# A change to a kernel

A Trainium2 kernel in Tile. Each change is traced through the code before it is run; then its result is given, and at the end why.

## The inputs

From the reference program:

~~~python
D_MODEL = 1024
BATCH = 1
SEQ = 512
DEPTH = 1
GRID_W = 64
CTX_LEN = 256
RET_HEADS = 4
RET_DK = 128
RET_DV = 128
RET_CHUNK = 128
GLA_HEADS = 4
GLA_DK = 64
GLA_DV = 128
GLA_RANK = 16
GLA_TAU = 16.0
GLA_CHUNK = 64
RET_WIDTH = RET_HEADS * RET_DV
GLA_WIDTH = GLA_HEADS * GLA_DV
D_MIX = RET_WIDTH + GLA_WIDTH
D_FF = 2816
N_MOD = 9
ROPE_BASE = 10000.0
EPS = 1e-6
IN_WIDTHS = (RET_HEADS * RET_DK, RET_HEADS * RET_DK, RET_WIDTH, RET_WIDTH,
             GLA_HEADS * GLA_DK, GLA_HEADS * GLA_DK, GLA_WIDTH, GLA_WIDTH, GLA_RANK, GLA_RANK)
IN_COLS = sum(IN_WIDTHS)
IN_SPLITS = tuple(int(v) for v in np.cumsum(IN_WIDTHS)[:-1])
N_ATTN_HEADS = 8
HEAD_DIM = 64
ATTN_WIDTH = N_ATTN_HEADS * HEAD_DIM
N_RG_BLOCKS = 8
RG_WIDTH = 512
RG_BLOCK = RG_WIDTH // N_RG_BLOCKS
MIX_WIDTH = ATTN_WIDTH + RG_WIDTH
IN_COLS_2 = 3 * ATTN_WIDTH + 2 * RG_WIDTH
DILATED_PATTERNS = ((128, 1), (512, 4), (2048, 16))
BAND_BLOCK = 64
ROPE_THETA = 10000.0
CONV_WIDTH = 4
RG_C = 8.0
def setup_inputs(seed=0):
    out = dict(first_inputs(seed))
    for name, value in second_inputs(seed + 1).items():
        if name != "x":
            out[name + "_2"] = value
    return out
def setup_inputs(seed=0):
    import zlib
    import numpy as np
    out = dict(_drawn_inputs(seed))
    spreads = {}
    factors = {'norm1_w': 5.843,
     'ret_norm_w': 6.61,
     'gla_norm_w': 6.976,
     'norm3_w': 6.271,
     'rg_a_b_2': 8.0,
     'rg_x_b_2': 8.0,
     'norm_cross_g_2': 8.0,
     'norm_mem_g_2': 6.988,
     'norm_mlp_g_2': 5.491}
    for name, (base, spread) in spreads.items():
        noise = np.random.default_rng([zlib.crc32(name.encode()), seed]).standard_normal(out[name].shape)
        drawn = base * np.exp(spread * noise) if base else spread * noise
        out[name] = jnp.asarray(drawn.astype(out[name].dtype))
    for name, factor in factors.items():
        out[name] = (out[name] * factor).astype(out[name].dtype)
    return out
~~~

## The kernel

This version passes the check below. Parts that the changes do not touch are left out, as marked.

~~~python
import heapq
import math
from contextlib import ExitStack
import numpy as np
import concourse.bass as bass
import concourse.tile as tile
from concourse import mybir
from concourse.masks import make_identity
from concourse._compat import with_exitstack
F32 = mybir.dt.float32
F32R = mybir.dt.float32r
I32 = mybir.dt.int32
U8 = mybir.dt.uint8
AF = mybir.ActivationFunctionType
ALU = mybir.AluOpType
P = 128
D = 1024
NK = D // P
NL = 512
NC = 256
DFF = 2816
NF = DFF // P
DFF2 = 4096
EPS = 1e-6
FFN1_GROUPS = (6, 6, 5, 5)
FFN2_GROUPS = (8, 7, 7)
MLP_GROUPS = (8, 8, 8, 8)
SLOTS = 60
WBUFS = 5
TAIL = 3
LEAD = 2
ALONE = 6
FIRST = 7
GROWN = 3
MOST = {"as": 2, "at": 2, "gl": 2, "gs": 4, "gx": 2, "rs": 2, "cs": 2, "ctp": 2, "rgr": 2, "rgi": 2}
LOOK = 12
LEVELS = (1, 2, 4, 8, 16, 32)
VEC = {}
_n = 0
for _name, _w in (
    ("norm1_w", 8), ("norm2_w", 8), ("norm3_w", 8), ("final_norm_w", 8),
    ("norm_mix_g_2", 8), ("norm_cross_g_2", 8), ("norm_mem_g_2", 8), ("norm_mlp_g_2", 8),
    ("norm_final_g_2", 8), ("ada_b", 72), ("ret_norm_w", 4), ("gla_norm_w", 4),
    ("gla_gate_b_f", 2), ("gla_gate_b_b", 2), ("conv_w_2", 16), ("conv_b_2", 4),
    ("rg_a_b_2", 8), ("rg_x_b_2", 8), ("rg_lambda_2", 8), ("ret_decay", 8),
# ... lines 46 to 48 left out
NVEC = _n
class View:
    def __init__(self, tile_, steps, shape, parts):
        self.tile, self.steps, self.shape, self.parts = tile_, steps, shape, parts
    def _with(self, step, probe):
        return View(self.tile, self.steps + (step,), probe.shape, self.parts)
    def _probe(self):
        return np.broadcast_to(np.int8(0), self.shape)
    def __getitem__(self, key):
        return self._with(lambda ap: ap[key], self._probe()[key])
    def rearrange(self, pattern, **sizes):
        inner = pattern.split("->")[1].replace("(", " ( ").replace(")", " ) ").split()
        n, known = self.shape[1], [sizes.get(x) for x in inner[1:]]
        rest = n // int(np.prod([x for x in known if x]))
        shape = (self.shape[0],) + tuple(x or rest for x in known)
        return self._with(lambda ap: ap.rearrange(pattern, **sizes), np.broadcast_to(np.int8(0), shape))
    def unsqueeze(self, axis):
        return self._with(lambda ap: ap.unsqueeze(axis), np.expand_dims(self._probe(), axis))
    def to_broadcast(self, shape):
        return self._with(lambda ap: ap.to_broadcast(shape), np.broadcast_to(np.int8(0), shape))
    def bitcast(self, dtype):
        return self._with(lambda ap: ap.bitcast(dtype), self._probe())
    def real(self):
        ap = self.tile.handle()
        for f in self.steps:
            ap = f(ap)
        return ap
class Planned(View):
    STRETCH = 256
    def __init__(self, make, key, dtype, shape):
        n = max(1, shape[1] // self.STRETCH) if len(shape) == 2 and key[0] != "pp" else 1
        super().__init__(self, (), tuple(shape), tuple(range(n)))
        self.make, self.key, self.dtype, self.got = make, key, dtype, None
        self.keys = (key,)
        self.writer, self.readers = [None] * n, [[] for _ in range(n)]
        self.first = self.last = None
        self.left = 0
    def __getitem__(self, key):
        v = super().__getitem__(key)
        if len(self.parts) > 1 and isinstance(key, tuple) and len(key) == 2 and isinstance(key[1], slice):
            at = range(self.shape[1])[key[1]]
            lo, hi = min(at[0], at[-1]), max(at[0], at[-1])
            v.parts = tuple(p for p in self.parts if lo < (p + 1) * self.STRETCH and hi >= p * self.STRETCH)
        return v
    def handle(self):
        if self.got is None:
            self.got = self.make()
        return self.got
class Engine:
    def __init__(self, plan, name, engine):
        self._plan, self._name, self._engine = plan, name, engine
    def __getattr__(self, method):
        def call(*args, **kwargs):
            self._plan.add(self._name, self._engine, method, args, kwargs)
        return call
TABLES = {
# ... lines 105 to 107 left out
class Plan:
    HOP = 130
    HOPS = {("PE", "ACT"): 190, ("PE", "DVE"): 190, ("DVE", "PE"): 250, ("ACT", "PE"): 250}
    CHAIN = 130
    SWITCH = 1300
    PATIENCE = 6000
    YIELD = 0.3
    TURN = 100
    STAY = 3000
    def __init__(self, tc):
        self.tc, self.ops, self.caps, self.warm, self.mark = tc, [], {}, False, 0
    def engine(self, name, engine):
        return Engine(self, name, engine)
    def tile(self, pool, shape, dtype, tag, name, bufs, spare=0, kind=None, most=0):
        self.caps[(pool.name, tag)] = bufs - spare
        t = Planned(lambda: pool.tile(shape, dtype, tag=tag, name=name, bufs=bufs), (pool.name, tag), dtype, shape)
        if most:
            t.keys += (("kind", kind),)
            self.caps[t.keys[1]] = most
        return t
# ... lines 128 to 147 left out
        tiles = {x.tile for x in ins + outs}
# ... lines 149 to 162 left out
        def cols(x):
            return int(np.prod(x.shape[1:]))
# ... lines 165 to 198 left out
        for _ in range(n):
# ... lines 200 to 220 left out
    def issue(self):
        ops, n = self.ops, len(self.ops)
        waiting = [len(o[5]) for o in ops]
        after = [[] for _ in ops]
# ... lines 225 to 350 left out
        for i in order:
# ... lines 352 to 357 left out
            for other in behind:
                self.tc.add_manual_dep(
# ... lines 360 to 362 left out
    WINDOW = 3000
@with_exitstack
def tile_two_blocks(ctx: ExitStack, tc: tile.TileContext, a: dict, out: bass.AP, dbg=None):
# ... lines 366 to 368 left out
    V, S_, G, T = (plan.engine(x, y) for x, y in (("DVE", nc.vector), ("ACT", nc.scalar), ("POOL", nc.gpsimd), ("PE", nc.tensor)))
    sync = plan.engine("SP", nc.sync)
    cp = ctx.enter_context(tc.tile_pool(name="cp", bufs=1))
    wp = ctx.enter_context(tc.tile_pool(name="wp", bufs=2))
    sp = ctx.enter_context(tc.tile_pool(name="sp", bufs=SLOTS))
    tp = ctx.enter_context(tc.tile_pool(name="tp", bufs=2))
    pp = ctx.enter_context(tc.tile_pool(name="pp", bufs=8, space=bass.MemoryType.PSUM))
    counter = [0]
    def fresh(base):
        counter[0] += 1
        return f"{base}_{counter[0]}"
    def slot(base="s"):
        return plan.tile(sp, [P, 512], F32, "s", fresh(base), SLOTS)
    def slotr(base="r"):
        return plan.tile(sp, [P, 512], F32R, "s", fresh(base), SLOTS)
    def pair(x, by=V):
        hi, lo = slotr("hi"), slotr("lo")
        split(hi, lo, x, by)
        return hi, lo
    def bank(base="p"):
        return plan.tile(pp, [P, 512], F32, "ps", fresh(base), 8, 0, base, MOST.get(base, 0))
    def wide4(base="w4"):
        return plan.tile(tp, [P, 1024], F32, "w4", fresh(base), 4)
    def small(cols, base="c", dt=F32):
        return plan.tile(cp, [P, cols], dt, fresh("t_" + base), fresh(base), 1)
    def dump(name, ap):
        if name in dbg:
            sync.dma_start(dbg[name], ap)
# ... lines 397 to 402 left out
    sync.dma_start(vec, a["vecs"])
    def col(name, i=0, n=1):
        o, w = VEC[name]
        return vec[:, o + i : o + i + n]
    def wraw(ap, cols):
        raw = plan.tile(wp, [P, 1024], F32, "wr", fresh("wr"), 6)
        sync.dma_start(raw[:, :cols], ap)
        return raw
    def wload(ap, cols=1024, by=V):
        raw = wraw(ap, cols)
        hi = plan.tile(wp, [P, 1024], F32R, "wh", fresh("wh"), WBUFS)
        lo = plan.tile(wp, [P, 1024], F32R, "wl", fresh("wl"), WBUFS)
        split(hi[:, :cols], lo[:, :cols], raw[:, :cols], by)
        return hi, lo
    def split(dst_hi, dst_lo, src, by=V):
        S_.activation(dst_hi, src, AF.Copy)
        by.tensor_tensor(dst_lo, src, dst_hi.bitcast(F32), op=ALU.subtract)
    def product(dst, x, y, start=True, stop=True):
        T.matmul(dst, x[0], y[0], start=start, stop=False)
        T.matmul(dst, x[0], y[1], start=False, stop=False)
        T.matmul(dst, x[1], y[0], start=False, stop=stop)
    def gemm(outs, lhs, rhs):
        n = len(lhs)
        for k in range(n):
            for s, o in enumerate(outs):
                T.matmul(o, lhs[k][0], rhs[s][k][0], start=(k == 0), stop=False)
                T.matmul(o, lhs[k][0], rhs[s][k][1], start=False, stop=False)
        for k in range(n):
            for s, o in enumerate(outs):
                T.matmul(o, lhs[k][1], rhs[s][k][0], start=False, stop=(k == n - 1))
    def wcols(w, n=NK, width=P):
        return [(w[0][:, k * width : (k + 1) * width], w[1][:, k * width : (k + 1) * width]) for k in range(n)]
    def wwide(ap):
        return wcols(wload(ap[:, :1024]), 4, 256) + wcols(wload(ap[:, 1024:]), 4, 256)
    def wspare(ap, width=P):
        raw, parts = wraw(ap, 1024), []
        for i in range(2):
            two = slotr("sh"), slotr("sl")
            split(*two, raw[:, 512 * i : 512 * i + 512])
            parts += wcols(two, 512 // width, width)
        return parts
    def sumsq(parts, add=True, base="ss", by=V):
        n = parts[0][0].shape[-1]
        terms = []
        for i, (x, sc) in enumerate(parts):
            q = slot(base)[:, :n]
            S_.activation(q, x, AF.Square, scale=sc)
            if add and terms and i + 1 < len(parts):
                by.tensor_tensor(terms[0], terms[0], q, op=ALU.add)
            else:
                terms.append(q)
        return terms
    def colsum(terms, dst):
        n = terms[0].shape[-1] // P
        for t in range(n):
            for i, q in enumerate(terms):
                T.matmul(dst[:, t : t + 1], q[:, t * P : (t + 1) * P], ones, start=(i == 0), stop=(i == len(terms) - 1))
    def rsqrt(m, cols):
        y = plan.tile(tp, [P, 32], F32, "rs_y", fresh("rsy"), 2)[:, :cols]
        t = plan.tile(tp, [P, 32], F32, "rs_t", fresh("rst"), 2)[:, :cols]
        V.tensor_scalar(y.bitcast(I32), m.bitcast(I32), 1, None, op0=ALU.logical_shift_right)
        V.tensor_scalar(y.bitcast(I32), y.bitcast(I32), -1, 0x5F3759DF, op0=ALU.mult, op1=ALU.add)
        for _ in range(3):
            V.tensor_mul(t, y, y)
            V.scalar_tensor_tensor(t, t, -0.5, m, op0=ALU.mult, op1=ALU.mult)
            V.scalar_tensor_tensor(y, t, 1.5, y, op0=ALU.add, op1=ALU.mult)
        return y
    def mean_eps(src, cols, scale):
        m = plan.tile(tp, [P, 32], F32, "rs_m", fresh("rsm"), 2)[:, :cols]
        V.tensor_scalar(m, src, scale, EPS, op0=ALU.mult, op1=ALU.add)
        return m
    def spread(y, n, dst):
        for t in range(n):
            T.matmul(dst[:, t * P : (t + 1) * P], y[:, t : t + 1].to_broadcast([P, P]), ident, start=True, stop=True)
    def rstd(views, by=V):
        n = views[0].shape[-1]
        st = bank("st")
        colsum(sumsq([(x, 1.0) for x in views], by=by), st)
        return rsqrt(mean_eps(st[:, : n // P], n // P, 1.0 / D), n // P)
    def rms_rstd(views, by=V):
        n = views[0].shape[-1]
        rb = bank("rb")
        spread(rstd(views, by), n // P, rb)
        return rb[:, :n]
    def factors(y, *scales):
        rb = bank("rb")
        spread(y, 4, rb)
        made = [slot("fac") for _ in scales]
        for t, sc in zip(made, scales):
            S_.activation(t, rb, AF.Copy, scale=sc)
        return made
    class Stream:
        def __init__(self, n, x):
            self.n, self.x, self.h = n, x, None
        def room(self):
            if self.n == 512:
                self.h = [(slotr("hh"), slotr("hl")) for _ in range(NK)]
            else:
                two = [slotr("h2") for _ in range(NK)]
                self.h = [(t[:, :NC], t[:, NC:]) for t in two]
    def cutp(pairs, a, b):
        if b - a == pairs[0][0].shape[-1]:
            return pairs
        return [(hi[:, a:b], lo[:, a:b]) for hi, lo in pairs]
    def fill(st, a, b, rb, gain, shift):
        for k in range(NK):
            h = slot("h")[:, : b - a]
            V.scalar_tensor_tensor(h, st.x[k][:, a:b], gain(k), rb, op0=ALU.mult, op1=ALU.mult)
            ((hi, lo),) = cutp([st.h[k]], a, b)
            S_.activation(hi, h, AF.Identity, bias=shift(k))
            V.scalar_tensor_tensor(lo, h, shift(k), hi.bitcast(F32), op0=ALU.add, op1=ALU.subtract)
    def renorm(gain, shift):
        def f(span):
            st, a, b = span
            if st.h is None or span[1] == 0:
                st.room()
            fill(st, a, b, rms_rstd([x[:, a:b] for x in st.x]), gain(st), shift(st))
        return f
    def carry(gain):
        def f(o):
            if o == 0:
                lat.room()
            hi, lo = lat.h[o]
            S_.activation(hi, lat.x[o], AF.Copy, scale=gain(o))
            V.scalar_tensor_tensor(lo, lat.x[o], gain(o), hi.bitcast(F32), op0=ALU.mult, op1=ALU.subtract)
        return f
    def tok_major(w, h, t, po):
        gemm([po], [(hh[:, t * P : (t + 1) * P], ll[:, t * P : (t + 1) * P]) for hh, ll in h], [w])
    def gemm_span(lhs, span, pairs):
        st, a, b = span
        po = bank()[:, : b - a]
        gemm([po], lhs, [cutp(pairs, a, b)])
        return po
    def project(lhs, pairs_of, update, streams, after=None, each=None, first=0):
# ... lines 537 to 551 left out
    def spans_of(streams):
        lat = streams[0]
        return [(lat, 0, 256), (lat, 256, 512), *((st, 0, st.n) for st in streams[1:])]
    def load(n, name, ap):
        per = 512 // n
        t = [slot(name) for _ in range(NK // per)]
        for k, x in enumerate(t):
            sync.dma_start(x, ap[:, per * k : per * k + per])
        return Stream(n, [t[k // per][:, (k % per) * n : (k % per + 1) * n] for k in range(NK)])
    mod = [[[small(1, "mod") for _ in range(NK)] for _ in range(2)] for c in range(2)]
    mod += [[small(NK, "mod") for _ in range(2 if c < 5 else 1)] for c in range(2, 9)]
    def ada(c, sets):
        junk = wide4("junk")
        for j in range(NK):
            w = wraw(a["ada_w"][c, j], 1024)
            for s in sets:
                V.tensor_tensor_reduce(junk, w, cond[s], 1.0, col("ada_b", NK * c + j), ALU.mult, ALU.add,
                                       accum_out=mod[c][s][:, j : j + 1])
            yield
    def ada_first(c, s, k, junk):
        w = wraw(a["ada_w"][c, k], 1024)
        V.tensor_tensor_reduce(junk, w, cond[s], 1.0, col("ada_b", NK * c + k), ALU.mult, ALU.add,
                               accum_out=mod[c][s][k])
    def gain_of(name, c, s):
        t = small(8, "gain")
        V.tensor_scalar(t, mod[c][s], 1.0, None, op0=ALU.add)
        V.tensor_mul(t, t, col(name, 0, 8))
        return lambda k: t[:, k : k + 1]
    def shift_of(c, s):
        return lambda k: mod[c][s][:, k : k + 1]
    def half_gate(c, s):
        t = small(8, "gate")
        V.tensor_scalar(t, mod[c][s], 0.5, None, op0=ALU.mult)
        return lambda k: t[:, k : k + 1]
    dp = ctx.enter_context(tc.tile_pool(name="dp", bufs=1, space=bass.MemoryType.DRAM))
    md = plan.tile(dp, [P, 4, NL], F32, "md", "md", 1)
    def memory():
        mem.room()
        for k in range(NK):
            hi, lo = mem.h[k]
            gain = col("norm_mem_g_2", k)
            S_.activation(hi, mem.x[k], AF.Copy, scale=gain)
            V.scalar_tensor_tensor(lo, mem.x[k], gain, hi.bitcast(F32), op0=ALU.mult, op1=ALU.subtract)
        ck2 = [slot("ck") for _ in range(2)]
        for u in range(4):
            po = bank()[:, :NC]
            gemm([po], wspare(a["w_ck"][u]), [mem.h])
            if u == 0:
                y = rstd(mem.x)
                rb, memf = bank("rb"), slot("fac")
                spread(y, 2, rb)
                S_.activation(memf[:, :NC], rb[:, :NC], AF.Copy)
            V.tensor_mul(ck2[u // 2][:, (u % 2) * NC : (u % 2 + 1) * NC], po, memf[:, :NC])
            yield
        cv = [slot("cv") for _ in range(2)]
        for u in range(2):
            w = wspare(a["w_cv"][u][:, :1024], 256) + wspare(a["w_cv"][u][:, 1024:], 256)
            for m in range(2):
                po = bank()[:, :256]
                tok_major(w, mem.h, m, po)
                S_.activation(cv[m][:, u * 256 : (u + 1) * 256], po, AF.Copy, scale=y[:, m : m + 1])
            yield
        for i, t in enumerate(ck2 + cv):
            sync.dma_start(md[:, i], t)
    def first_norm(st):
        rb = slot("rbs")[:, : st.n]
        S_.activation(rb, rms_rstd(st.x), AF.Copy)
        s = 0 if st is lat else 1
        junk = wide4("junk")
        st.room()
        for k in range(NK):
            gain, b = small(1, "gain"), mod[0][s][k]
            ada_first(1, s, k, junk)
            V.scalar_tensor_tensor(gain, mod[1][s][k], 1.0, col("norm1_w", k), op0=ALU.add, op1=ALU.mult)
            ada_first(0, s, k, junk)
            x = slot("xn")[:, : st.n]
            V.tensor_mul(x, st.x[k], rb)
            hi, lo = st.h[k]
            S_.activation(hi, x, AF.Identity, scale=gain, bias=b)
            S_.activation(x, x, AF.Identity, scale=gain, bias=b)
            V.tensor_sub(lo, x, hi.bitcast(F32))
            yield
    def conditions(s):
        t = wide4("cond")
        sync.dma_start(t, a["cond"][:, 1024 * s : 1024 * s + 1024])
        S_.activation(t, t, AF.Silu)
        return t
    cond = [conditions(0), None]
    lat = load(NL, "x", a["xT"])
    xt = lat.x
    mem = load(NC, "mem", a["memT"])
    early = memory()
    for _ in range(2):
        next(early)
    normal = first_norm(lat)
    sums, ups = [], []
    def begin(i, *ks):
        for k in ks:
            T.matmul(sums[i], ups[i][k][0], lat.h[k][0], start=(k == 0), stop=False)
            T.matmul(sums[i], ups[i][k][0], lat.h[k][1], start=False, stop=False)
            T.matmul(sums[i], ups[i][k][1], lat.h[k][0], start=False, stop=(k == NK - 1))
    for k in range(NK):
        next(normal)
        for i in range(len(ups)):
            begin(i, k)
        for i in range(len(ups), min(FIRST, k + 2)):
            ups.append(wcols(wload(a["ffn1_up"][i])) if i < WBUFS else wspare(a["ffn1_up"][i]))
            sums.append(bank())
            begin(i, *range(k + 1))
    for _ in early:
        pass
    ctx_ = load(NC, "ctx", a["ctxT"])
    cond[1] = conditions(1)
    def per_stream(f):
        made = {}
        def get(st):
            if st not in made:
                made[st] = f(0 if st is lat else 1)
            return made[st]
        return get
# ... lines 672 to 675 left out
        V.tensor_tensor(xa, xa, x, op=ALU.min)
        V.tensor_scalar(xa, xa, -87.0, None, op0=ALU.max)
        big = 12582912.0
        V.tensor_scalar(n, xa, 1.4426950408889634, big, op0=ALU.mult, op1=ALU.add)
# ... lines 680 to 686 left out
        V.tensor_scalar(n, n, 127.0, 8388608.0, op0=ALU.add, op1=ALU.mult)
# ... lines 688 to 690 left out
        V.tensor_scalar(z, e, 2.0, None, op0=ALU.add)
# ... lines 692 to 698 left out
        V.scalar_tensor_tensor(s, z, 2.0, s, op0=ALU.mult, op1=ALU.mult)
# ... lines 700 to 704 left out
            def finish(span, t, hi, lo, p1, p3):
                _, x, y = span
                S_.activation(t[:, x:y], p1, AF.Silu)
                V.tensor_mul(t[:, x:y], t[:, x:y], p3)
                split(hi, lo, t[:, x:y])
# ... lines 710 to 740 left out
            def update(span, o, po):
                st, x, y = span
                V.scalar_tensor_tensor(st.x[o][:, x:y], po, gate(st)(o), st.x[o][:, x:y], op0=ALU.mult, op1=ALU.add)
# ... lines 744 to 748 left out
    def ffn1_side(f):
        if f < 4:
            for _ in range(2):
                next(normal, None)
        else:
            for _ in range(4 if f < 6 else 3):
                next(rest, None)
# ... lines 756 to 763 left out
    xd = plan.tile(dp, [P, NK, NL], F32, "xd", "xd", 1)
# ... lines 765 to 771 left out
    def lead(n):
        leading[0] = n
    def fm(ap, with_ctx, evac):
        w = wcols(wload(ap))
        ps = [bank()] + ([bank()[:, :NC]] if with_ctx else [])
# ... lines 777 to 788 left out
        if with_ctx:
            evac(None, ps[1])
    def keep(dst, scale=1.0, dst_c=None):
        def f(sl, po):
            if sl is None:
                S_.activation(dst_c, po, AF.Copy)
            else:
                S_.activation(dst[:, sl], po, AF.Copy, scale=scale)
        return f
    def times(dst, factor):
        return lambda sl, po: V.tensor_mul(dst[:, sl], po, factor[:, sl])
    rank_l = slot("rankl")
# ... lines 801 to 803 left out
    gw = slot("gw")
# ... lines 805 to 809 left out
    lvl = plan.tile(sp, [P, 2048], U8, "s", "lvl", SLOTS)
# ... lines 811 to 820 left out
    for j in range(2):
        fm(a["w_gk"][j], True, keep(gk[j], 1.0, gkc[j]))
        fm(a["w_gq"][j], False, keep(gq[j], 0.125))
    def log_gate(zdir, ft, h, n, c):
        base = 32 * zdir
        pz = bank("pz")[:, :n]
# ... lines 827 to 829 left out
        S_.activation(e, pz, AF.Abs, bias=b)
        S_.activation(e, e, AF.Exp, scale=-1.0)
        S_.activation(e, e, AF.Ln, bias=1.0)
        g = slot("gg")[:, :n]
        V.tensor_scalar(g, pz, b, 0.0, op0=ALU.add, op1=ALU.min)
# ... lines 835 to 839 left out
        return c
    cum_l = [[log_gate(z, ft, rank_l, NL, slot("gc")) for z in range(2)] for ft in range(2)]
    cum_c = []
    for ft in range(2):
        c2 = slot("gcc")
        cum_c.append([log_gate(z, ft, rank_c, NC, c2[:, z * NC : (z + 1) * NC]) for z in range(2)])
    def value_units(ap, dst):
        for u in range(2):
            w = wwide(ap[u])
            for t in range(6):
                po = bank()[:, :256]
                if t < 4:
                    tok_major(w, hl_, t, po)
                else:
                    tok_major(w, hc_, t - 4, po)
                S_.activation(dst[t][:, u * 256 : (u + 1) * 256], po, AF.Copy)
    def value_pairs(ap):
        w, made = wwide(ap), []
        for t in range(6):
            po, two = bank()[:, :256], slotr("gv")
            if t < 4:
                tok_major(w, hl_, t, po)
            else:
                tok_major(w, hc_, t - 4, po)
            made.append((two[:, :256], two[:, 256:]))
            split(*made[-1], po)
        return made
    zmul = [None] * 8
    stat = plan.tile(cp, [P, 32], F32, "mstat", "mstat", 1)
    i16 = 1.0 / 16.0
    def head_out(h, o_ps, kind):
        sq = slot("osq")
        S_.activation(sq, o_ps, AF.Square)
        o = slot("o")
        S_.activation(o, o_ps, AF.Copy)
        zmul[h] = o
        return sq
    def head_stats(h, sq):
        st = bank("ost")
        colsum([sq], st)
        V.tensor_copy(stat[:, 4 * h : 4 * h + 4], st[:, :4])
    sqs = []
    for ft in range(2):
        bf, bb = cum_l[ft]
        cf, cb = cum_c[ft]
        q, k, kc = gq[ft], gk[ft], gkc[ft]
        gv = value_pairs(a["w_gv"][ft])
        fa = plan.tile(tp, [P, 6, 8], F32, "fa", fresh("fa"), 2)
        A128Q, A128K, A256Q, A256K, AXQF, AXQB = range(6)
        fc = plan.tile(tp, [P, 2, 4], F32, "fc", fresh("fc"), 2)
        V.memset(fa, 0.0)
        V.memset(fc, 0.0)
        tf, tb = bf[:, 63::64], bb[:, 0::64]
        tcf, tcb = cf[:, 63::64], cb[:, 0::64]
        for c in (0, 4):
# ... lines 895 to 897 left out
            V.tensor_copy(fa[:, A128K, c + 3 : c + 4], tb[:, c + 2 : c + 3])
        def scan(dst, src):
            n = src.shape[-1]
            V.tensor_tensor_scan(dst, onec[:, :n], src, 0.0, ALU.mult, ALU.add)
        scan(fa[:, A256Q, 5:8], tf[:, 4:7])
        scan(fa[:, A256Q, 2::-1], tb[:, 3:0:-1])
        scan(fa[:, A256K, 2::-1], tf[:, 3:0:-1])
        scan(fa[:, A256K, 5:8], tb[:, 4:7])
        scan(fa[:, AXQF, 1:8], tf[:, 0:7])
        scan(fa[:, AXQB, 6::-1], tb[:, 7:0:-1])
        scan(fc[:, 0, 2::-1], tcf[:, 3:0:-1])
        scan(fc[:, 1, 1:4], tcb[:, 0:3])
        S_.activation(fa, fa, AF.Exp, scale=i16)
        S_.activation(fc, fc, AF.Exp, scale=i16)
        def c64(x):
            return x.rearrange("p (c t) -> p c t", t=64)
        def to_edge(cum, n, edge, e):
            V.tensor_sub(c64(e), c64(cum)[:, :, edge : edge + 1].to_broadcast([P, n // 64, 64]), c64(cum))
            S_.activation(e, e, AF.Exp, scale=i16)
            return e
        def decay(cum, n):
            e = slot("dc")[:, :n]
            S_.activation(e, cum, AF.Exp, scale=i16)
            return e
        def scaled(x, e):
            V.tensor_mul(e, e, x)
            return e
        QF, QB = scaled(q, decay(bf, NL)), scaled(q, decay(bb, NL))
        KF, KB = scaled(k, to_edge(bf, NL, 63, slot("ed"))), scaled(k, to_edge(bb, NL, 0, slot("ed")))
        kx = slot("kx")
        KCF, KCB = scaled(kc, to_edge(cf, NC, 63, kx[:, :NC])), scaled(kc, to_edge(cb, NC, 0, kx[:, NC:]))
        def far(dst, src, f, c0, c1):
            V.tensor_tensor(c64(dst)[:, c0:c1], c64(src)[:, c0:c1],
                            f[:, c0:c1].unsqueeze(2).to_broadcast([P, c1 - c0, 64]), op=ALU.mult)
        Q128, K128, Q256, K256 = slot("q128"), slot("k128"), slot("q256"), slot("k256")
        for c in (0, 4):
            far(Q128, QB, fa[:, A128Q], c, c + 2)
            far(Q128, QF, fa[:, A128Q], c + 2, c + 4)
            far(K128, KF, fa[:, A128K], c, c + 2)
            far(K128, KB, fa[:, A128K], c + 2, c + 4)
        far(Q256, QB, fa[:, A256Q], 0, 4)
        far(Q256, QF, fa[:, A256Q], 4, 8)
        far(K256, KF, fa[:, A256K], 0, 4)
        far(K256, KB, fa[:, A256K], 4, 8)
        XQF, XQB = slot("xqf"), slot("xqb")
        far(XQF, QF, fa[:, AXQF], 0, 8)
        far(XQB, QB, fa[:, AXQB], 0, 8)
        far(KCF, KCF, fc[:, 0], 0, 4)
        far(KCB, KCB, fc[:, 1], 0, 4)
        over = wide4("over")
        low, high = slice(0, 64), slice(64, 128)
        for of, ob, o in ((XQF, XQB, over[:, :NL]), (KCF, KCB, over[:, NL : NL + NC])):
            sync.dma_start(o[low], of[high])
            sync.dma_start(o[high], ob[high])
            sync.dma_start(of[high], ob[low])
        ctxk, ctxq = (KCF, over[:, NL : NL + NC]), (XQF, over[:, :NL])
        pg = [[slot("pg") for _ in range(4)] for _ in range(2)]
        q2 = slot("q2")
        S_.activation(q2, q, AF.Copy, scale=2.0)
        po = [bank("go") for _ in range(2)]
        def blocks(dst, x, y, r):
            for t in range(4):
                for s in range(2):
                    c = slice(t * P + 64 * s, t * P + 64 * s + 64)
                    T.matmul(dst[64 * s : 64 * s + 64, 64 * t : 64 * t + 64], x[r, c], y[r, c], start=True, stop=True)
        pd = wide4("pd")
        halves = [slice(0, 64), slice(64, 128)]
        for t in range(4):
            both = [bank("gs") for _ in range(2)]
            tt, e0, e1 = slice(t * P, (t + 1) * P), slice(t * P, t * P + 64), slice(t * P + 64, (t + 1) * P)
            ot = slice((t ^ 1) * P, ((t ^ 1) + 1) * P)
            oh = slice(256, 512) if t < 2 else slice(0, 256)
            for x, y, rows, at, to in ((k, q2, slice(0, P), tt, tt), (KF, QF, slice(0, 64), e0, e1),
                                       (KB, QB, slice(64, P), e1, e0), (K128, Q128, slice(0, P), tt, ot),
                                       (K256, Q256, slice(0, P), tt, oh)):
                for ps, r in zip(both, halves):
                    T.matmul(ps[rows, to], x[r, at], y[r, to], start=True, stop=True)
            for hh, ps in enumerate(both):
                S_.activation(pg[hh][t], ps, AF.Copy)
        for hh, r in enumerate(halves):
            for t in range(2):
                ps = bank("gx")
                tt = slice(t * P, (t + 1) * P)
                T.matmul(ps, ctxk[hh][:, tt], ctxq[hh], start=True, stop=True)
                pc = slotr("pch"), slotr("pcl")
                split(*pc, ps)
                product(po[hh], [x[:, hh * P : (hh + 1) * P] for x in gv[4 + t]], pc, t == 0, False)
            ps = bank("gd")[:, :NC]
            blocks(ps, k, q2, r)
            S_.activation(pd[:, hh * NC : hh * NC + NC], ps, AF.Copy)
        for li, h in enumerate(LEVELS):
            def pairs(x):
                return x.rearrange("p (b s t) -> p b s t", s=2, t=h)
            nb = NL // (2 * h)
# ... lines 992 to 1002 left out
            V.tensor_mul(ka, ka, k)
            for hh in range(2):
                r = slice(64 * hh, 64 * hh + 64)
                ps = bank("gl")[:, :NC]
                blocks(ps, ka, qa, r)
                V.copy_predicated(pd[:, hh * NC : hh * NC + NC], lvl[li], ps)
        for hh in range(2):
            h = 2 * ft + hh
            for t in range(4):
                for s in range(2):
                    rows, c = slice(64 * s, 64 * s + 64), slice(hh * NC + 64 * t, hh * NC + 64 * t + 64)
                    G.tensor_copy(pg[hh][t][rows, t * P + 64 * s : t * P + 64 * s + 64], pd[rows, c])
                product(po[hh], [x[:, hh * P : (hh + 1) * P] for x in gv[t]], pair(pg[hh][t], (V, G)[t % 2]), False, t == 3)
            sqs.append((4 + h, head_out(4 + h, po[hh], 1)))
        if ft == 1:
            for x in sqs:
                head_stats(*x)
    rv = [slot("rv") for _ in range(6)]
    rq = [slot("rq") for _ in range(4)]
    rk = [slot("rk") for _ in range(4)]
    rkc2 = [slot("rkc") for _ in range(2)]
    rkc = [rkc2[i // 2][:, (i % 2) * NC : (i % 2 + 1) * NC] for i in range(4)]
    rqp, rkp, rkcp = [None] * 4, [None] * 4, []
    gcos, gsin = slot("gcos"), slot("gsin")
    sync.dma_start(gcos, a["grid_cos"])
    sync.dma_start(gsin, a["grid_sin"])
    def swapped(t):
        s = slot("sw")
        for b in range(4):
            c = b ^ 1
            sync.dma_start(s[32 * b : 32 * b + 32], t[32 * c : 32 * c + 32])
        return s
    def rotated(dst, t, cos, sin):
        s = swapped(t)
        V.tensor_mul(s, s, sin)
        V.tensor_mul(t, t, cos)
        V.tensor_add(dst, s, t)
# ... lines 1040 to 1052 left out
    for t in range(6):
        mu = plan.tile(tp, [P, 4], F32, "mu", fresh("mu"), 2)
        v3 = rv[t].rearrange("p (h e) -> p h e", e=P)
        V.tensor_reduce(mu, v3, axis=mybir.AxisListType.X, op=ALU.add)
        V.tensor_scalar(mu, mu, -1.0 / P, None, op0=ALU.mult)
        V.tensor_tensor(v3, v3, mu.unsqueeze(2).to_broadcast([P, 4, P]), op=ALU.add)
# ... lines 1059 to 1061 left out
    V.tensor_scalar(twice, ident, 1.0, None, op0=ALU.add)
# ... lines 1063 to 1067 left out
    for h in range(4):
# ... lines 1069 to 1078 left out
        po = bank("ro")
        for t in range(6):
            ps = bank("rs")
            pr = slot("pr")
            if t < 4:
                product(ps, [x[:, t * P : (t + 1) * P] for x in rkp[h]], rqp[h])
                V.tensor_mul(pr, ps, m[:, (3 - t) * P : (3 - t) * P + 512])
            else:
                c = t - 4
                at = (h % 2) * NC + c * P
                product(ps, [x[:, at : at + P] for x in rkcp[h // 2]], rqp[h])
                V.tensor_mul(pr, ps, mc[:, (1 - c) * P : (1 - c) * P + 512])
            product(po, [x[:, h * P : (h + 1) * P] for x in rvp[t]], pair(pr, V), t == 0, t == 5)
        head_stats(h, head_out(h, po, 0))
    for h in range(8):
        dump(f"o_{h}", zmul[h])
    for h in range(8):
        def ev_gate(sl, pl):
            g = slot("gt")
            S_.activation(g, pl, AF.Silu)
            c = col("ret_norm_w", h) if h < 4 else col("gla_norm_w", h - 4)
            V.scalar_tensor_tensor(zmul[h], zmul[h], c, g, op0=ALU.mult, op1=ALU.mult)
        fm(a["w_rg"][h] if h < 4 else a["w_gg"][h - 4], False, ev_gate)
    y = rsqrt(mean_eps(stat, 32, 1.0 / P), 32)
    mix = []
    for h in range(8):
        rb = bank("orb")
        spread(y[:, 4 * h : 4 * h + 4], 4, rb)
        V.tensor_mul(zmul[h], zmul[h], rb)
        mix.append(pair(zmul[h]))
    def projection(name, pairs, gate, after=None, each=None, nk=NK, first=0):
        def update(span, o, po):
            _, x, y = span
            xs = lat.x[o][:, x:y]
            if gate is None:
                V.tensor_add(xs, po, xs)
            else:
                V.scalar_tensor_tensor(xs, po, gate(o), xs, op0=ALU.mult, op1=ALU.add)
        project(lambda o: wcols(wload(a[name][o], nk * P), nk), lambda st: pairs, update, [lat], after, each, first)
# ... lines 1118 to 1140 left out
    xd2 = plan.tile(dp, [P, NK, NL], F32, "xd2", "xd2", 1)
# ... lines 1142 to 1153 left out
    V.tensor_scalar(ang, ang, invf, None, op0=ALU.mult)
# ... lines 1155 to 1172 left out
    V.scalar_tensor_tensor(psin, psin, sgn, mix1, op0=ALU.mult, op1=ALU.mult)
# ... lines 1174 to 1181 left out
        def parts(w, scale, name):
            x, hi, lo = slot(name + "t"), slotr(name + "h"), slotr(name + "l")
            fm(w, False, lambda _, pl: S_.activation(x, pl, AF.Copy, scale=scale))
            rotated(x, x, pcos, psin)
            S_.activation(hi, x, AF.Copy)
            V.tensor_sub(lo, x, hi.bitcast(F32))
            return hi, slotr(name + "s"), lo
# ... lines 1189 to 1195 left out
        for one, two in ((h0, h1), (lo, slotr("akm"))):
# ... lines 1197 to 1206 left out
    V.tensor_scalar(sp4, sp4, 4.0, None, op0=ALU.mult)
    uc = [None] * 4
    def convolve(i):
        ub = wide4("ub")
        V.memset(ub[:, 0:2], 0.0)
        V.memset(ub[:, 514:515], 0.0)
        fm(a["w2_u"][i], False, times(ub[:, 2:514], mix1))
        uc[i] = slot("uc")
        V.tensor_scalar(uc[i], ub[:, 0:512], col("conv_w_2", i), col("conv_b_2", i), op0=ALU.mult, op1=ALU.add)
        for w in range(1, 4):
            V.scalar_tensor_tensor(uc[i], ub[:, w : w + 512], col("conv_w_2", 4 * w + i), uc[i],
                                   op0=ALU.mult, op1=ALU.add)
    mix = [None] * 8
    def attend(hp):
        pt = []
        for hh in range(2):
            for i in range(4):
# ... lines 1224 to 1228 left out
                mx = plan.tile(tp, [P, 1], F32, "mx", fresh("mx"), 4)
                dn = plan.tile(tp, [P, 1], F32, "dn", fresh("dn"), 4)
# ... lines 1231 to 1242 left out
        po = bank("ao")
# ... lines 1244 to 1255 left out
        made = []
# ... lines 1257 to 1287 left out
    def gated(i):
        gy = slot("gy")
        fm(a["w2_y"][i], False, times(gy, mix1))
        S_.activation(gy, gy, AF.Gelu_apprx_tanh)
        V.tensor_mul(gy, gy, rec[i])
        dump(f"rec_{i}", gy)
        mix[4 + i] = pair(gy)
    def values():
        for u in range(2):
            w = wwide(a["w2_v"][u])
            for t in range(4):
                po = bank()[:, :256]
                tok_major(w, lat.h, t, po)
                S_.activation(av[t][:, u * 256 : (u + 1) * 256], po, AF.Copy, scale=mixf[:, t : t + 1])
# ... lines 1302 to 1325 left out
        w, po = wcols(wload(a["w2_out"][o])), bank()
# ... lines 1327 to 1330 left out
    for o, (w, po) in enumerate(begun):
# ... lines 1332 to 1346 left out
    for h in range(4):
        pt = []
        for i in range(4):
            ps = bank("cs")[:, :NC]
            T.matmul(ps, cq[h][:, i * P : (i + 1) * P], ck[h], start=True, stop=True)
            mx = plan.tile(tp, [P, 1], F32, "mx", fresh("mx"), 4)
            dn = plan.tile(tp, [P, 1], F32, "dn", fresh("dn"), 4)
# ... lines 1354 to 1364 left out
        po = bank("co")
# ... lines 1366 to 1375 left out
    def last_norm(span):
        _, x, y = span
        rb = rms_rstd([t[:, x:y] for t in lat.x])
        for k in range(NK):
            o = slot("out")[:, : y - x]
            V.scalar_tensor_tensor(o, lat.x[k][:, x:y], col("norm_final_g_2", k), rb, op0=ALU.mult, op1=ALU.mult)
            sync.dma_start(out[:, k, x:y], o)
# ... lines 1383 to 1388 left out
            def ev_m(sl, pl):
                V.scalar_tensor_tensor(t, pl, 0.0, mlpf, op0=ALU.max, op1=ALU.mult)
                S_.activation(t, t, AF.Square)
                split(*pr, t)
            fm(a["mlp_up"][f], False, ev_m)
            hid.append(pr)
        def update(span, o, po):
            _, x, y = span
            V.tensor_add(lat.x[o][:, x:y], po, lat.x[o][:, x:y])
# ... lines 1398 to 1400 left out
    plan.issue()
def _units(w):
    k, m = w.shape
    t = w.reshape(k // P, P, m // P, P)
    return np.ascontiguousarray(t.transpose(2, 1, 0, 3)).reshape(m // P, P, k)
def _wide(w, width=256):
    k, m = w.shape
    t = w.reshape(k // P, P, m // width, width)
    return np.ascontiguousarray(t.transpose(2, 1, 0, 3)).reshape(m // width, P, (k // P) * width)
def _cols(v):
    return v.reshape(-1, P).T
def _fm(x):
    n, f = x.shape
    return np.ascontiguousarray(x.T.reshape(f // P, P, n).transpose(1, 0, 2))
def _constants():
# ... lines 1416 to 1421 left out
    row, colm = (i // 64).astype(f32), (i % 64).astype(f32)
# ... lines 1423 to 1440 left out
    lc = np.where(cnt > 0, np.log(np.maximum(cnt, 1).astype(np.float64)), -1e30).astype(f32)
    c["log_count"] = np.ascontiguousarray(lc.reshape(4, P, NL).transpose(1, 0, 2))
    return c
def _arrange(inputs):
# ... lines 1445 to 1449 left out
    def put(name, v):
        o, w = VEC[name]
        vecs[:, o : o + w] = v
    for name in ("norm1_w", "norm2_w", "norm3_w", "final_norm_w", "norm_mix_g_2", "norm_cross_g_2", "norm_mem_g_2",
                 "norm_mlp_g_2", "norm_final_g_2", "ada_b", "ret_norm_w", "gla_norm_w", "gla_gate_b_f",
                 "gla_gate_b_b", "conv_w_2", "conv_b_2", "rg_a_b_2", "rg_x_b_2", "rg_lambda_2"):
        put(name, _cols(g[name]))
    put("ret_decay", np.concatenate([g["ret_decay_f"][0], g["ret_decay_b"][0]])[None, :])
    r["cond"] = np.ascontiguousarray(np.broadcast_to(np.concatenate([g["c"][0], g["c_ctx"]])[None, :], (P, 2 * D)))
    r["vecs"] = vecs
    r["positions"] = np.ascontiguousarray(np.broadcast_to(g["positions_2"].reshape(1, NL), (P, NL)))
    w = g["ada_w"][0].reshape(D, 9, D)
    r["ada_w"] = np.ascontiguousarray(w.transpose(1, 2, 0)).reshape(9, NK, P, D)
    def ffn(pre, w1, w3, w2, groups):
        if w3 is not None:
            r[pre + "_up"] = np.ascontiguousarray(
                np.stack([_units(w1), _units(w3)], axis=1)).reshape(2 * NF, P, D)
        else:
            r[pre + "_up"] = _units(w1)
        f0 = 0
        for i, F in enumerate(groups):
            r[f"{pre}_dn{i}"] = _units(w2[f0 * P : (f0 + F) * P])
            f0 += F
    ffn("ffn1", g["ffn1_w1"][0], g["ffn1_w3"][0], g["ffn1_w2"][0], FFN1_GROUPS)
    ffn("ffn2", g["ffn2_w1"][0], g["ffn2_w3"][0], g["ffn2_w2"][0], FFN2_GROUPS)
    ffn("mlp", g["w_mlp_in_2"][0], None, g["w_mlp_out_2"][0], MLP_GROUPS)
    w = g["w_in"][0]
    r["w_rq"], r["w_rk"] = _units(w[:, 0:512]), _units(w[:, 512:1024])
    r["w_rv"], r["w_rg"] = _wide(w[:, 1024:1536]), _units(w[:, 1536:2048])
    r["w_gq"], r["w_gk"] = _units(w[:, 2048:2304]), _units(w[:, 2304:2560])
# ... lines 1480 to 1483 left out
    gw = np.zeros((48, 256), f32)
# ... lines 1485 to 1496 left out
        for kind, name in enumerate(("rg_a_w_2", "rg_x_w_2")):
# ... lines 1498 to 1503 left out
def kernel(**inputs):
# ... lines 1505 to 1511 left out
    for name, v in arrays.items():
        v = np.ascontiguousarray(v)
        feed[f"in_{name}_dram"] = v
        aps[name] = nc.dram_tensor(f"in_{name}_dram", v.shape, _mybir.dt.from_np(v.dtype), kind="ExternalInput").ap()
    out = nc.dram_tensor("out_0_dram", (P, NK, NL), _mybir.dt.float32, kind="ExternalOutput").ap()
# ... lines 1517 to 1522 left out
~~~

## The check

Each version is built for the chip and then run in the instruction-level simulator with its race detector on. The run must end, and the outputs must be finite and agree with the reference within bounds. A version can fail by a data race, a semaphore race, a deadlock, NaN or inf, wrong values, a read of memory that it has not written, or a refusal by the build. The simulator fills memory that was never written with NaN and refuses most reads of bytes that still belong to an earlier tile. Tile gives a tile its slot at its first write; tiles of one tag take their slots in the order in which the code first writes them, while other ready work may be reordered; a deadlock over slots is found when the kernel is built. The race detector takes semaphore waits and drains, with what follows from them, as order. Queue order serves between TensorE's matmuls and transposes, except in the row-tile case below; on another engine it does not order a compute instruction's write after an earlier compute instruction's read, whatever the distance. It also counts as data races, when nothing orders them, two engines on one PSUM bank and 32-partition quadrant, reads included; two matmuls from different row tiles of one tiling mode into one bank and quadrant; and two Pool instructions in which different Q7 cores both read or both write the same 16 partitions, the cores being counted from each operand's start partition. A wait on an engine's compute instruction covers its earlier compute instructions. Most reads of SBUF or PSUM bytes last written under another tensor's name are refused, padding included.

## Change 1, to the kernel above

~~~diff
--- before.py
+++ after.py
@@ -30,9 +30,9 @@
 TAIL = 3
 LEAD = 2
 ALONE = 6
-FIRST = 7
+FIRST = 6
 GROWN = 3
-MOST = {"as": 2, "at": 2, "gl": 2, "gs": 4, "gx": 2, "rs": 2, "cs": 2, "ctp": 2, "rgr": 2, "rgi": 2}
+MOST = {"am": 1, "as": 2, "at": 2, "gl": 2, "gs": 4, "gx": 2, "gw": 2, "rs": 2, "cs": 2, "ctp": 2, "rgr": 2, "rgi": 2}
 LOOK = 12
 LEVELS = (1, 2, 4, 8, 16, 32)
 VEC = {}
@@ -558,7 +558,8 @@
         for k, x in enumerate(t):
             sync.dma_start(x, ap[:, per * k : per * k + per])
         return Stream(n, [t[k // per][:, (k % per) * n : (k % per + 1) * n] for k in range(NK)])
-    mod = [[[small(1, "mod") for _ in range(NK)] for _ in range(2)] for c in range(2)]
+    both = [small(2, "mod") for _ in range(NK)]
+    mod = [[[t[:, s : s + 1] for t in both] for s in range(2)], [[small(1, "mod") for _ in range(NK)] for _ in range(2)]]
     mod += [[small(NK, "mod") for _ in range(2 if c < 5 else 1)] for c in range(2, 9)]
     def ada(c, sets):
         junk = wide4("junk")
@@ -572,6 +573,11 @@
         w = wraw(a["ada_w"][c, k], 1024)
         V.tensor_tensor_reduce(junk, w, cond[s], 1.0, col("ada_b", NK * c + k), ALU.mult, ALU.add,
                                accum_out=mod[c][s][k])
+    def ada_shift(k):
+        w, po = wraw(a["ada_k"][k], 1024), bank("am")[:, :2]
+        for i in range(NK):
+            T.matmul(po, w[:, i * P : (i + 1) * P], condk[:, 2 * i : 2 * i + 2], start=(i == 0), stop=(i == NK - 1))
+        V.tensor_scalar(both[k], po, col("ada_b", k), None, op0=ALU.add)
     def gain_of(name, c, s):
         t = small(8, "gain")
         V.tensor_scalar(t, mod[c][s], 1.0, None, op0=ALU.add)
@@ -623,7 +629,8 @@
             gain, b = small(1, "gain"), mod[0][s][k]
             ada_first(1, s, k, junk)
             V.scalar_tensor_tensor(gain, mod[1][s][k], 1.0, col("norm1_w", k), op0=ALU.add, op1=ALU.mult)
-            ada_first(0, s, k, junk)
+            if s == 0:
+                ada_shift(k)
             x = slot("xn")[:, : st.n]
             V.tensor_mul(x, st.x[k], rb)
             hi, lo = st.h[k]
@@ -636,13 +643,16 @@
         sync.dma_start(t, a["cond"][:, 1024 * s : 1024 * s + 1024])
         S_.activation(t, t, AF.Silu)
         return t
-    cond = [conditions(0), None]
     lat = load(NL, "x", a["xT"])
     xt = lat.x
     mem = load(NC, "mem", a["memT"])
     early = memory()
     for _ in range(2):
         next(early)
+    cond = [conditions(0), None]
+    condk = small(2 * NK, "condk")
+    sync.dma_start(condk, a["cond_k"])
+    S_.activation(condk, condk, AF.Silu)
     normal = first_norm(lat)
     sums, ups = [], []
     def begin(i, *ks):
@@ -855,6 +865,8 @@
                 S_.activation(dst[t][:, u * 256 : (u + 1) * 256], po, AF.Copy)
     def value_pairs(ap):
         w, made = wwide(ap), []
+        full = [slot("gvf") for _ in range(2)]
+        full = [full[t // 2][:, (t % 2) * 256 : (t % 2 + 1) * 256] for t in range(4)]
         for t in range(6):
             po, two = bank()[:, :256], slotr("gv")
             if t < 4:
@@ -862,28 +874,36 @@
             else:
                 tok_major(w, hc_, t - 4, po)
             made.append((two[:, :256], two[:, 256:]))
+            if t < 4:
+                S_.activation(full[t], po, AF.Copy)
             split(*made[-1], po)
-        return made
+        return made, full
+    none = small(64, "none")
+    V.memset(none, 0.0)
     zmul = [None] * 8
     stat = plan.tile(cp, [P, 32], F32, "mstat", "mstat", 1)
     i16 = 1.0 / 16.0
-    def head_out(h, o_ps, kind):
+    def head_out(h, o_ps, own=()):
         sq = slot("osq")
-        S_.activation(sq, o_ps, AF.Square)
         o = slot("o")
         S_.activation(o, o_ps, AF.Copy)
+        for i, x in enumerate(own):
+            V.tensor_add(c64(o)[:, i::2], c64(x), c64(o)[:, i::2])
+        S_.activation(sq, o, AF.Square)
         zmul[h] = o
         return sq
     def head_stats(h, sq):
         st = bank("ost")
         colsum([sq], st)
         V.tensor_copy(stat[:, 4 * h : 4 * h + 4], st[:, :4])
+    def c64(x):
+        return x.rearrange("p (c t) -> p c t", t=64)
     sqs = []
     for ft in range(2):
         bf, bb = cum_l[ft]
         cf, cb = cum_c[ft]
         q, k, kc = gq[ft], gk[ft], gkc[ft]
-        gv = value_pairs(a["w_gv"][ft])
+        gv, gvf = value_pairs(a["w_gv"][ft])
         fa = plan.tile(tp, [P, 6, 8], F32, "fa", fresh("fa"), 2)
         A128Q, A128K, A256Q, A256K, AXQF, AXQB = range(6)
         fc = plan.tile(tp, [P, 2, 4], F32, "fc", fresh("fc"), 2)
@@ -909,8 +929,6 @@
         scan(fc[:, 1, 1:4], tcb[:, 0:3])
         S_.activation(fa, fa, AF.Exp, scale=i16)
         S_.activation(fc, fc, AF.Exp, scale=i16)
-        def c64(x):
-            return x.rearrange("p (c t) -> p c t", t=64)
         def to_edge(cum, n, edge, e):
             V.tensor_sub(c64(e), c64(cum)[:, :, edge : edge + 1].to_broadcast([P, n // 64, 64]), c64(cum))
             S_.activation(e, e, AF.Exp, scale=i16)
@@ -951,7 +969,6 @@
             sync.dma_start(o[high], ob[high])
             sync.dma_start(of[high], ob[low])
         ctxk, ctxq = (KCF, over[:, NL : NL + NC]), (XQF, over[:, :NL])
-        pg = [[slot("pg") for _ in range(4)] for _ in range(2)]
         q2 = slot("q2")
         S_.activation(q2, q, AF.Copy, scale=2.0)
         po = [bank("go") for _ in range(2)]
@@ -962,18 +979,6 @@
                     T.matmul(dst[64 * s : 64 * s + 64, 64 * t : 64 * t + 64], x[r, c], y[r, c], start=True, stop=True)
         pd = wide4("pd")
         halves = [slice(0, 64), slice(64, 128)]
-        for t in range(4):
-            both = [bank("gs") for _ in range(2)]
-            tt, e0, e1 = slice(t * P, (t + 1) * P), slice(t * P, t * P + 64), slice(t * P + 64, (t + 1) * P)
-            ot = slice((t ^ 1) * P, ((t ^ 1) + 1) * P)
-            oh = slice(256, 512) if t < 2 else slice(0, 256)
-            for x, y, rows, at, to in ((k, q2, slice(0, P), tt, tt), (KF, QF, slice(0, 64), e0, e1),
-                                       (KB, QB, slice(64, P), e1, e0), (K128, Q128, slice(0, P), tt, ot),
-                                       (K256, Q256, slice(0, P), tt, oh)):
-                for ps, r in zip(both, halves):
-                    T.matmul(ps[rows, to], x[r, at], y[r, to], start=True, stop=True)
-            for hh, ps in enumerate(both):
-                S_.activation(pg[hh][t], ps, AF.Copy)
         for hh, r in enumerate(halves):
             for t in range(2):
                 ps = bank("gx")
@@ -982,6 +987,23 @@
                 pc = slotr("pch"), slotr("pcl")
                 split(*pc, ps)
                 product(po[hh], [x[:, hh * P : (hh + 1) * P] for x in gv[4 + t]], pc, t == 0, False)
+        for t in range(4):
+            both = [bank("gs") for _ in range(2)]
+            tt, e0, e1 = slice(t * P, (t + 1) * P), slice(t * P, t * P + 64), slice(t * P + 64, (t + 1) * P)
+            ot = slice((t ^ 1) * P, ((t ^ 1) + 1) * P)
+            oh = slice(256, 512) if t < 2 else slice(0, 256)
+            no = slice(0, 64)
+            for x, y, rows, at, by, to in (
+                    (none, none, halves[0], no, no, e0), (none, none, halves[1], no, no, e1),
+                    (KF, QF, halves[0], e0, e1, e1), (KB, QB, halves[1], e1, e0, e0),
+                    (K128, Q128, slice(0, P), tt, ot, ot), (K256, Q256, slice(0, P), tt, oh, oh)):
+                for ps, r in zip(both, halves):
+                    T.matmul(ps[rows, to], x[r, at], y[r, by], start=True, stop=True)
+            for hh, ps in enumerate(both):
+                two = slotr("sgh"), slotr("sgl")
+                split(*two, ps)
+                product(po[hh], [x[:, hh * P : (hh + 1) * P] for x in gv[t]], two, False, t == 3)
+        for hh, r in enumerate(halves):
             ps = bank("gd")[:, :NC]
             blocks(ps, k, q2, r)
             S_.activation(pd[:, hh * NC : hh * NC + NC], ps, AF.Copy)
@@ -1006,14 +1028,15 @@
                 ps = bank("gl")[:, :NC]
                 blocks(ps, ka, qa, r)
                 V.copy_predicated(pd[:, hh * NC : hh * NC + NC], lvl[li], ps)
+        own = [bank("gw") for _ in range(2)]
+        for hh in range(2):
+            for t in range(4):
+                d = slice(hh * NC + 64 * t, hh * NC + 64 * t + 64)
+                for rows, dst in zip(halves, own):
+                    T.matmul(dst[:, d], gvf[t][rows, hh * P : (hh + 1) * P], pd[rows, d], start=True, stop=True)
         for hh in range(2):
             h = 2 * ft + hh
-            for t in range(4):
-                for s in range(2):
-                    rows, c = slice(64 * s, 64 * s + 64), slice(hh * NC + 64 * t, hh * NC + 64 * t + 64)
-                    G.tensor_copy(pg[hh][t][rows, t * P + 64 * s : t * P + 64 * s + 64], pd[rows, c])
-                product(po[hh], [x[:, hh * P : (hh + 1) * P] for x in gv[t]], pair(pg[hh][t], (V, G)[t % 2]), False, t == 3)
-            sqs.append((4 + h, head_out(4 + h, po[hh], 1)))
+            sqs.append((4 + h, head_out(4 + h, po[hh], [x[:, hh * NC : hh * NC + NC] for x in own])))
         if ft == 1:
             for x in sqs:
                 head_stats(*x)
@@ -1089,7 +1112,7 @@
                 product(ps, [x[:, at : at + P] for x in rkcp[h // 2]], rqp[h])
                 V.tensor_mul(pr, ps, mc[:, (1 - c) * P : (1 - c) * P + 512])
             product(po, [x[:, h * P : (h + 1) * P] for x in rvp[t]], pair(pr, V), t == 0, t == 5)
-        head_stats(h, head_out(h, po, 0))
+        head_stats(h, head_out(h, po))
     for h in range(8):
         dump(f"o_{h}", zmul[h])
     for h in range(8):
@@ -1456,6 +1479,8 @@
         put(name, _cols(g[name]))
     put("ret_decay", np.concatenate([g["ret_decay_f"][0], g["ret_decay_b"][0]])[None, :])
     r["cond"] = np.ascontiguousarray(np.broadcast_to(np.concatenate([g["c"][0], g["c_ctx"]])[None, :], (P, 2 * D)))
+    r["cond_k"] = np.ascontiguousarray(np.stack([_cols(g["c"][0]), _cols(g["c_ctx"])], axis=2).reshape(P, 2 * NK))
+    r["ada_k"] = _units(g["ada_w"][0][:, :D])
     r["vecs"] = vecs
     r["positions"] = np.ascontiguousarray(np.broadcast_to(g["positions_2"].reshape(1, NL), (P, NL)))
     w = g["ada_w"][0].reshape(D, 9, D)
~~~

### Trace

1. The hunks, in order.
- `FIRST` 7 to 6. `MOST` gains `"am": 1` and `"gw": 2`.
- `mod[0]` becomes column views of eight `[128, 2]` tiles `both`.
- New `ada_shift`: one `wr` tile, one bank `am`, 8 matmuls, one VectorE add into `both[k]`.
- `first_norm` calls `ada_shift(k)` only for `s == 0`, in place of `ada_first(0, s, k, junk)`.
- `conditions(0)` moves later. New tile `condk` `[128, 16]`.
- `value_pairs` also copies tiles 0 to 3 as fp32 into two `gvf` slots.
- New zero tile `none` `[128, 64]`.
- `head_out` adds `own` into `o` and squares `o`. `c64` moves out of the loop.
- The eight `pg` slots go. The `gs` loop moves after the `gx` loop, zeroes the diagonal blocks and feeds `po` directly.
- Two banks `gw` take the diagonal products. The Pool copies go.
- `_arrange` gains `cond_k` and `ada_k`.

2. Does `ada_shift` compute the shift? `_units` gives `ada_k[k][p, i*128+m] = ada_w[i*128+p, k*128+m]`, over columns 0 to 1023, which is chunk `c = 0`. `cond_k[p, 2i+s]` is element `i*128+p` of `c` (s=0) or `c_ctx` (s=1). The matmul contracts partitions, so `po[m, s]` sums over i = 0..7 with `start=(i == 0)`. For k=7 the outputs are features 896 to 1023, and `col("ada_b", 7)` equals the old `NK * 0 + 7`. Operands are fp32 SBUF with a PSUM output `[128, 2]`. VectorE reads only those two written columns. The values match the old reduction.

3. Who writes `mod[0][1][k]` for the context stream? `V.tensor_scalar(both[k], po, ...)` writes both columns during `first_norm(lat)`. The loop `for k in range(NK): next(normal)` covers k = 0..7 before `ctx_` is loaded. `condk` is written by its DMA and then by Silu, ahead of `normal = first_norm(lat)`. `cond` is bound before the generator's first `ada_first(1, ...)`.

4. Does the later `both = [bank("gs") ...]` corrupt the closure in `ada_shift`? It rebinds the same function-level name, but only in the GLA loop. All eight `ada_shift` calls ran earlier, and `mod[0]` holds its own views. `c64` is bound before the first `head_out` call. The name reuse does no harm.

5. PSUM count in the opening loop. `min(FIRST, k + 2)` gives sums 0 and 1 at k=0, sum 3 at k=2, and sum 5 at k=4. From then on six banks are held through k=7, the end of the loop. One `am` bank at a time makes 7 of 8. The `rb` bank of `first_norm` is copied to `rbs` and freed, and `memory` keeps no PSUM bank across its yields. Units 0 to 4 use the five `wh`/`wl` buffers and unit 5 uses `wspare`. The `wr` tile of `ada_shift` replaces one load by another and is freed after eight matmuls. How `swiglu` consumes `sums` is left out, as is `issue`.

6. Is each `gs` bank fully written before `split(*two, ps)` reads all 512 columns? Take t=1: `e0` = 128:192, `e1` = 192:256, `ot` = 0:128, `oh` = 256:512.
- Rows 0:64 get zeros at `e0` and `KF·QF` at `e1`.
- Rows 64:128 get `KB·QB` at `e0` and zeros at `e1`.
- All rows get `ot` and `oh`.

For t=3, `tt` = 384:512, `ot` = 256:384 and `oh` = 0:256, again complete. For t=0, 0:128, 128:256 and 256:512 cover the bank. Every matmul has `start=True`. The Trainium skill, PSUM — Partial Sum Buffer, states that such a matmul clears bits and leaves data in place, so earlier blocks survive. `none` is memset over all 128 partitions, so `none[r, 0:64]` is written for both halves.

7. Row tiles in `gs`. `zip(both, halves)` sends operand rows 0:64 to `both[0]` and rows 64:128 to `both[1]`, so each bank sees one row tile. In `split`, the VectorE subtract reads `dst_hi`, so it follows the ScalarE read of the bank.

8. The accumulation in `po[hh]`. The group opens in the `gx` loop with `t == 0` and continues at t=1. It takes four `gs` products and closes with `t == 3`. No other group shares a `go` bank. Where the old code overwrote the diagonal with `pd`, the scores now hold zero, so the diagonal must arrive once, through `own`.

9. Does it? `blocks` puts keys of chunk (t, s) against queries of chunk (t, s) at `pd[64s:64s+64, hh*256+64t : +64]`. That covers all 128 rows of columns 0 to 511.
- For hh=0, t=0, s=0: `own[0][:, 0:64] = gvf[0][0:64, 0:128].T @ pd[0:64, 0:64]`.
- For hh=1, t=3, s=1: `own[1][:, 448:512]` comes from `gvf[3][64:128, 128:256]` and `pd[64:128, 448:512]`. Both operands start at partition 64.

`gvf[t]` holds the token rows of tile t, so rows 64:128 are the keys of chunk s=1. The query columns are `t*128 + 64s`, which is chunk `2t+s` of `o`. `c64(o)[:, i::2]` picks chunks i, i+2, i+4, i+6, shape `[128, 4, 64]`, and `c64(x)` of a 256-column view has the same shape. The mapping agrees, and all 512 columns of both banks are written.

10. Bank safety of `own`. `zip(halves, own)` binds row tile 0 to `own[0]` and row tile 64 to `own[1]`, and the two live tiles occupy separate banks. The VectorE adds for hh=0 touch the banks that the hh=1 matmuls write. The code writes all sixteen matmuls first, and Tile orders two engines on one bank of a tile. Each `tensor_add` has one PSUM input, within the limit that the same skill page sets for VectorE. The copy, the two adds and the square on `o` are data dependencies.

11. `gvf` writes. `S_.activation(full[t], po, AF.Copy)` fills halves 0:256 and 256:512 of two slots for t = 0..3. The comprehension reads the old list `full` before rebinding it. The extra ScalarE read and the VectorE read of `po` share one tile, so Tile orders them.

12. Banks and slots in the GLA loop. Two `go` banks stay until `head_out`. Beside them each phase needs at most two at once: the `gs` pair, or the `gw` pair, which equals its cap of 2. The matmuls into `own` depend on `pd`, whose `gd` and `gl` banks are freed by then. The minimum is 4 of 8. Eight `pg` slots go and two `gvf` slots come, so tag `s` is relieved. New `cp` space is a few hundred bytes per partition. The removed Pool copies ordered only `pg`, which no longer exists.

13. Retention heads call `head_out(h, po)` with `own=()`. `o` is an fp32 copy of `po`, so its square is unchanged. For GLA the square now includes the diagonal term, as the statistic needs.

14. Weighing. No printed line gives a fault. The remaining exposure is in the left-out `swiglu` with six begun sums and in `issue` with the new caps, where a slot deadlock is possible but not indicated. The riskiest new access is the set of half-height matmuls into `own`, closed by `for rows, dst in zip(halves, own)`. The forecast is that the version passes.

Verdict before the run: it passes the check (chance of passing: 85 in 100).

### Result

The version passed the check.

## Why change 1 passed

A near version failed with a data race:

~~~text
PsumBankConflict: PSUM bank conflict (core 0): PE WRITE(go_1112_6447) and the earlier PE WRITE(go_1112_6447) both use PSUM bank 4, partitions 0-31, and nothing orders them: the earlier instruction is PE instruction #4275 and engine PE is only synchronized with PE instructions through #4248. PSUM collision: two Tensor Engine matmuls from different row tiles (stationary operands at SBUF partitions 0 and 64, tiling mode 64x128) write the same PSUM bank quadrant (partitions 0-127 and 0-127) without ordering. The PE array runs different row tiles of one tiling mode concurrently; on trn2 this is NRT error 1004 (PSUM_COLLISION) at 4 or more fp32 columns per matmul and silently wrong sums at 1-2 col [cut]
~~~

From that version to this one (the hunks that bear on the fault; 4 others are left out):

~~~diff
--- before.py
+++ after.py
@@ -884,9 +884,11 @@
     stat = plan.tile(cp, [P, 32], F32, "mstat", "mstat", 1)
     i16 = 1.0 / 16.0
-    def head_out(h, o_ps, kind):
+    def head_out(h, o_ps, own=()):
         sq = slot("osq")
-        S_.activation(sq, o_ps, AF.Square)
         o = slot("o")
         S_.activation(o, o_ps, AF.Copy)
+        for i, x in enumerate(own):
+            V.tensor_add(c64(o)[:, i::2], c64(x), c64(o)[:, i::2])
+        S_.activation(sq, o, AF.Square)
         zmul[h] = o
         return sq
@@ -1001,5 +1003,5 @@
                 two = slotr("sgh"), slotr("sgl")
                 split(*two, ps)
-                product(po[hh], [x[:, hh * P : (hh + 1) * P] for x in gv[t]], two, False, False)
+                product(po[hh], [x[:, hh * P : (hh + 1) * P] for x in gv[t]], two, False, t == 3)
         for hh, r in enumerate(halves):
             ps = bank("gd")[:, :NC]
@@ -1027,12 +1029,13 @@
                 blocks(ps, ka, qa, r)
                 V.copy_predicated(pd[:, hh * NC : hh * NC + NC], lvl[li], ps)
+        own = [bank("gw") for _ in range(2)]
+        for hh in range(2):
+            for t in range(4):
+                d = slice(hh * NC + 64 * t, hh * NC + 64 * t + 64)
+                for rows, dst in zip(halves, own):
+                    T.matmul(dst[:, d], gvf[t][rows, hh * P : (hh + 1) * P], pd[rows, d], start=True, stop=True)
         for hh in range(2):
             h = 2 * ft + hh
-            for t in range(4):
-                for s, rows in enumerate(halves):
-                    at = t * P + 64 * s
-                    T.matmul(po[hh][:, at : at + 64], gvf[t][rows, hh * P : (hh + 1) * P],
-                             pd[rows, hh * NC + 64 * t : hh * NC + 64 * t + 64], start=False, stop=True)
-            sqs.append((4 + h, head_out(4 + h, po[hh], 1)))
+            sqs.append((4 + h, head_out(4 + h, po[hh], [x[:, hh * NC : hh * NC + NC] for x in own])))
         if ft == 1:
             for x in sqs:
~~~

The weakest place is the diagonal product `T.matmul(dst[:, d], gvf[t][rows, hh * P : (hh + 1) * P], pd[rows, d], start=True, stop=True)`. Its operands start at partition 0 or 64, so it uses two row tiles, each writing all 128 PSUM partitions. `for rows, dst in zip(halves, own)` with `own = [bank("gw") for _ in range(2)]` gives each row tile its own bank. `c64(o)[:, i::2]` then puts the blocks back on even and odd chunks.

The rule comes from the Trainium skill, PSUM — Partial Sum Buffer: TensorE writes from different row tiles of one tiling mode into one bank and quadrant collide unless software orders them. The message agrees.

The near version wrote `po[hh][:, at : at + 64]` inside `for s, rows in enumerate(halves)`, sending both row tiles into one `go` bank. The message names `go_1112_6447`, stationary operands at partitions 0 and 64, tiling mode 64x128, and synchronization only through #4248 against the earlier #4275. The pair is likely two neighbouring matmuls with `s` 0 and 1.

In the earlier kernel `po[hh]` received only full-height `product` calls, because Pool copies first placed `pd` into `pg`. A chip run of this version: not run.

The trace in hindsight. Step 10 decided it: `zip(halves, own)` keeps row tiles 0 and 64 in separate banks, the exact line the near version lacked. Step 9 confirmed the chunk mapping, and step 7 made the same row-tile check for `gs`.

Step 5 rested partly on left-out lines, `swiglu` and `issue`, and said so. Step 12's bank minimum assumed the left-out level loop holds no further bank. The result settles the doubts of step 14 for the build and the simulator: six begun sums and the caps `"am": 1` and `"gw": 2` gave no slot deadlock and no wrong values.

To carry over. When a change adds matmuls whose operands start at partitions 0 and 64, check the destination of each: different row tiles of one tiling mode that write the same quadrant need separate PSUM tiles, or a wait or an explicit drain between them, since disjoint columns of one bank and TensorE queue order do not separate them.
